# A change to a kernel

A Trainium2 kernel in raw Bass. Each change is traced through the code before it is run; then its result is given, and at the end why.

## The inputs

From the reference program:

~~~python
D_MODEL = 1024
BATCH = 1
SEQ = 512
DEPTH = 2
N_EVEN = (DEPTH + 1) // 2
N_ODD = DEPTH // 2
GDN_HEAD_DIM = 128
GDN_WIDTH = D_MODEL // 2
GDN_HEADS = GDN_WIDTH // GDN_HEAD_DIM
CONV_K = 4
CHUNK = 64
S5_WIDTH = D_MODEL - GDN_WIDTH
S5_GROUP = 16
S5_GROUPS = S5_WIDTH // S5_GROUP
S5_STATE = 64
SB_HEAD_DIM = 128
SB_HEADS = D_MODEL // SB_HEAD_DIM
QBLOCK = 128
FFN_HIDDEN = -(-8 * D_MODEL // (3 * 256)) * 256
EVEN_IN = 4 * GDN_WIDTH + 2 * GDN_HEADS + S5_WIDTH
NORM_EPS = 1e-6
kernel_name = "hybrid_gdn_s5_stickbreak_adaln"
~~~

The reference program's inputs, by name, type and shape:

~~~text
x: float32 [1, 512, 1024]
c: float32 [1, 1024]
ada_w: float32 [2, 1024, 6144]
ada_b: float32 [2, 6144]
norm_mix_w: float32 [2, 1024]
norm_ffn_w: float32 [2, 1024]
ffn_w_in: float32 [2, 1024, 5632]
ffn_w_out: float32 [2, 2816, 1024]
hy_w_in: float32 [1, 1024, 2568]
hy_conv_w: float32 [1, 4, 1536]
hy_a_log: float32 [1, 4]
hy_dt_bias: float32 [1, 4]
hy_head_norm_w: float32 [1, 128]
s5_lam_re: float32 [1, 32, 64]
s5_lam_im: float32 [1, 32, 64]
s5_log_dt: float32 [1, 32]
s5_b_re: float32 [1, 32, 64, 16]
s5_b_im: float32 [1, 32, 64, 16]
s5_c_re: float32 [1, 32, 16, 64]
s5_c_im: float32 [1, 32, 16, 64]
s5_d: float32 [1, 512]
s5_glu_w: float32 [1, 512, 512]
s5_glu_b: float32 [1, 512]
hy_w_out: float32 [1, 1024, 1024]
sb_w_in: float32 [1, 1024, 3072]
sb_w_out: float32 [1, 1024, 1024]
final_norm_w: float32 [1024]
~~~

## The kernel

This version passes the check below. Parts that the changes do not touch are left out, as marked.

~~~python
from contextlib import ExitStack
import numpy as np
import concourse.bass as bass
from concourse import mybir
F32 = mybir.dt.float32
F32R = mybir.dt.float32r
I32 = mybir.dt.int32
ALU = mybir.AluOpType
ACT = mybir.ActivationFunctionType
AX = mybir.AxisListType
P = 128
T = 512
D = 1024
KT = D // P
TT = T // P
F = 2816
W = 512
NH = 4
# ... lines 19 to 26 left out
B_U, B_QKV, B_Z, B_GLU, B_OUT0, B_FF0 = 0, 4, 16, 20, 24, 32
# ... lines 28 to 50 left out
def trunk(nc, x, c, ada_w, ada_b, norm_mix_w, norm_ffn_w, ffn_w_in, ffn_w_out, hy_w_in, hy_conv_w,
# ... lines 52 to 55 left out
    with ctx:
# ... lines 57 to 63 left out
        hn_hi = at("hn_hi", 64, [P, KT, T], F32R)
        hn_lo = at("hn_lo", 80, [P, KT, T], F32R)
# ... lines 66 to 100 left out
        ada0_acc = [at("ada0_acc0", 186, [P, 1024]), at("ada0_acc1", 194.5, [P, 1024])]
        conv = at("conv", 96, [P, 3, NH, T])
        z_act = at("z_act", 138, [P, NH, T])
        def gdn(name, offset):
            return at(name, offset, [P, NH, TT, P])
        kT, qT, bT = gdn("kT", 96), gdn("qT", 104), gdn("bT", 112)
        attnT, LT = gdn("attnT", 104), gdn("LT", 112)
        q_tok, k_tok, v_tok = gdn("q_tok", 120), gdn("k_tok", 128), gdn("v_tok", 64)
        kb_tok, qd_tok = gdn("kb_tok", 72), gdn("qd_tok", 80)
# ... lines 110 to 116 stand in the diff
        sb_qk = at("sb_qk", 144, [P, 2, 4, T])
        sb_v = at("sb_v", 160, [P, TT, 4, P])
        zb = [at("zb0", 168, [P, 1280]), at("zb1", 136, [P, 1280])]
        e_b = at("e_b", 173, [P, 1280])
        sp_hi, sp_lo = at("sp_hi", 178, [P, 1280], F32R), at("sp_lo", 183, [P, 1280], F32R)
        w_b = at("w_b", 112, [P, 1280])
# ... lines 123 to 130 left out
        ident, ones, triu, tril, below = (small(n, [P, P])
                                          for n in ("ident", "ones", "triu", "tril", "below"))
        bd16 = small("bd16", [P, P])
        level = [small(f"level{i}", [P, P]) for i in range(3)]
        tmp = [small(f"tmp{i}", [P, T]) for i in range(2)]
        S = at("S", 194.5, [P, NH, P])
# ... lines 137 to 139 left out
        vec_a, vec_b = at("vec_a", 202.5, [96, P]), at("vec_b", 203.0, [97, P])
        ba_row = at("ba_row", 202.5, [8, T])
        vb = small("vb", [P, 97])
        ada_bias = small("ada_bias", [P, 96])
# ... lines 144 to 162 left out
        banks = ctx.enter_context(nc.psum_tensor("banks", [P, 8, T], F32))
        bank = [banks[:, i, :] for i in range(8)]
# ... lines 165 to 172 left out
        x_in, vec_in, c_in, lam_in, bc_in, gdn_in = (sem(n) for n in (
# ... lines 174 to 176 left out
        vec_t, vec_ready, c_ready = sem("vectors_turned"), sem("vectors_ready"), sem("c_ready")
# ... lines 178 to 182 left out
        ada_used, mod_sum, mod_done = sem("ada_tiles_used"), sem("mod_summed"), sem("mod_ready")
# ... lines 184 to 213 left out
        dec_exp, dec_done, lt_done, dat_done, x0_done = (sem(n) for n in (
# ... lines 215 to 233 left out
        def wait_drained(eng, name, hd):
            q = GDN_AT[(name, hd)]
            eng.wait_ge(drained[q % 4], q // 4 + 1)
        def bc(ap, n):
            return ap.unsqueeze(2).to_broadcast([P, ap.shape[1], n])
        def perm(ap):
            return ap.rearrange("p (c j) -> p j c", j=SC)
        def ada_steps(eng, layer, n_f, body):
            if layer == 0:
                body(0, False)
                with eng.Fori(1, 5) as i:
# ... lines 245 to 247 left out
            else:
                with eng.Fori(0, n_f // 2) as i:
# ... lines 250 to 252 left out
        def _(sp):
            def load_slot(n, s, views, first=False):
                if not first:
                    sp.wait_ge(lo_done, n - 1)
                for dst, src in views:
                    sp.dma_start(dst, src).then_inc(raw_in[s], 16)
            def cols(wt, col, k=KT, width=256):
                def views(s):
                    half = k // 2
                    dst = raw[s][:, 0:k * width].rearrange("p (k m) -> p k m", k=k)
                    src = wt[:, bass.ds(col, width)].rearrange("(k p) m -> p k m", p=P)
                    return [(dst[:, 0:half, :], src[:, 0:half, :]), (dst[:, half:k, :], src[:, half:k, :])]
                return views
            def ada0_tile(part, t):
                n = 8 * part + t
                if n >= 18:
                    sp.wait_ge(ada_used, n - 1)
                src = ada_w[0].rearrange("(p t) n -> p t n", t=8)[:, t, part * D:(part + 1) * D]
                sp.dma_start(ada0_in[n % 2][:, :], src).then_inc(ada0_ld[n % 2], 16)
# ... lines 272 to 276 left out
            for g in range(4):
                if g == 3:
                    sp.wait_ge(ada_used, 4)
# ... lines 280 to 282 left out
                if g == 1:
                    load_slot(0, 0, cols(w, U0)(0), first=True)
            load_slot(1, 1, cols(w, U0 + 256)(1), first=True)
            for s in range(2):
                load_slot(2 + s, s, cols(w, 256 * s)(s))
            for t in range(4):
                sp.wait_ge(block_free, B_U + t + 1)
                sp.dma_start(u_dram[:, t * P:(t + 1) * P, :].rearrange("j p c -> p j c"),
                             u_perm[:, t, :, :]).then_inc(u_out, 16)
            sp.wait_ge(u_out, 64)
            sp.wait_ge(w_done, 8)
# ... lines 294 to 313 stand in the diff
                sp.dma_start(y_dram[i].rearrange("(g h) c -> h g c", h=GH),
                             u_rows[i * GH:(i + 1) * GH, :, :]).then_inc(y_out, 16)
            sp.wait_ge(y_out, 128)
            for t in range(4):
                sp.dma_start(y_s5[:, t, :, :],
# ... lines 319 to 321 left out
            for s in range(2):
                load_slot(10 + s, s, cols(s5_glu_w[0], 256 * s, k=4)(s))
            with sp.Fori(0, 2) as i:
                for s in range(2):
                    load_slot(12 + 2 * i + s, s, cols(hy_w_out[0], 512 * i + 256 * s)(s))
            def ffn(layer, slot):
                first = 0
                for half, n_f in enumerate(HALVES):
# ... lines 330 to 337 left out
                    with sp.Fori(0, n_f // 2) as i:
# ... lines 339 to 341 left out
                    with sp.Fori(0, 2) as i:
                        for s in range(4):
                            load_slot(slot + 4 * i + s, s % 2,
                                      cols(rows, 512 * i + 128 * s, k=n_f, width=P)(s % 2))
# ... lines 346 to 348 left out
            with sp.Fori(0, 2) as i:
                for pair in range(2):
                    for kind in range(3):
                        s = (3 * pair + kind) % 2
                        load_slot(54 + 6 * i + 3 * pair + kind, s,
                                  cols(sb_w_in[0], kind * D + 256 * pair + 512 * i)(s))
            with sp.Fori(0, 2) as i:
                for s in range(2):
                    load_slot(66 + 2 * i + s, s, cols(sb_w_out[0], 512 * i + 256 * s)(s))
# ... lines 358 to 364 left out
        def _(pe):
# ... lines 366 to 379 left out
            def four_blocks(slot, unit, rhs_hi, rhs_lo, k_tiles=KT, drained_units=3, first=False):
                for s in range(2):
                    slot_ready(slot + s)
                    for j in range(2):
                        r = 2 * s + j
                        if not first:
                            pe.wait_ge(block_free, unit + r - 3)
                        gemm(unit + r, r, s, j, rhs_hi, rhs_lo, k_tiles)
            def norm(n):
                pe.wait_ge(sq_added, 8 * (n + 1))
                for c_ in range(TT):
                    last = pe.matmul(bank[6][:, c_:c_ + 1], sq_sum[:, c_ * P:(c_ + 1) * P],
                                     ones[:, 0:1], start=True, stop=True)
                last.then_inc(ss_done, 1)
                pe.wait_ge(diag_done, n + 1)
# ... lines 395 to 411 stand in the diff
                if k >= 4:
                    pe.wait_ge(x_done, k - 3)
                for t in range(TT):
# ... lines 415 to 420 stand in the diff
                    last = pe.transpose(bank[4 + part][:, q * P:(q + 1) * P], c_raw[:, part, q, :],
# ... lines 422 to 428 stand in the diff
                pe.wait_ge(hn_done, k + 1)
                last = pass3(bank[5][0:8, :], w_ba_hi[:, k, :], w_ba_lo[:, k, :], hn_hi[:, k, :],
                             hn_lo[:, k, :], k == 0, k == KT - 1)
            last.then_inc(ba_rows, 1)
            four_blocks(0, B_U, hn_hi, hn_lo, first=True)
            pe.wait_ge(lam_done, 1)
            for n in range(18):
                row = (16 + n) if n < 16 else 12 + (n - 16)
                last = pe.transpose(bank[6][:, 16 * n:16 * n + 16], lam[:, row, :], ident[0:16, 0:16])
            last.then_inc(lam_t, 1)
            pe.wait_ge(ba_copied, 1)
            pe.wait_ge(mod_done, 1)
            for t in range(TT):
                last = pe.transpose(bank[7][:, 300 + 8 * t:308 + 8 * t], ba_row[:, t * P:(t + 1) * P],
                                    ident[0:8, 0:8])
            last.then_inc(ba_sum, 1)
            pe.wait_ge(wt_done, 2)
            for q in range(8):
# ... lines 447 to 450 left out
                for r in range(4):
                    i = 4 * (q % 4) + r
                    last = pe.transpose(bank[b][:, r * P:(r + 1) * P],
                                        src[:, i, :, :].rearrange("p j h -> p (j h)"), ident[:, :])
# ... lines 455 to 467 left out
                    o = bank[b][0:GH, r * P:(r + 1) * P]
                    pe.matmul(o, bb_re[rows, i, :], v_re[rows, i, 0:SC, :], start=True, stop=False)
                    last = pe.matmul(o, bb_im[rows, i, :], v_im[rows, i, 0:SC, :], start=False, stop=True)
                last.then_inc(k_sum, 1)
            pe.wait_ge(g_done, 1)
# ... lines 473 to 483 stand in the diff
                    b = 4 + 2 * part + hb
                    for r in range(8):
                        for par in range(2):
                            i = 8 * hb + r
                            last = pe.matmul(bank[b][64 * par:64 * par + 64, r * NC:(r + 1) * NC],
# ... lines 489 to 499 stand in the diff
                for r in range(8):
                    i, g = i0 + r, 2 * (i0 + r) + par
                    o = bank[4 + q][:, r * NC:(r + 1) * NC]
                    pe.matmul(o, m_in[:, g, :], u_rows[:, g, :], start=True, stop=False)
                    o = bank[4 + q][:, r * NC + 1:(r + 1) * NC]
                    pe.matmul(o, v_re[rows, i, 1:SC + 1, :], s_re[rows, i, 0:NC - 1],
                              start=False, stop=False)
                    last = pe.matmul(o, v_im[rows, i, 1:SC + 1, :], s_im[rows, i, 0:NC - 1],
                                     start=False, stop=True)
# ... lines 509 to 515 stand in the diff
                    pe.wait_ge(drained[q % 4], q // 4)
                for c_ in range(n):
                    last = f(bank[b][:, c_ * P:(c_ + 1) * P], c_)
                last.then_inc(gdn_done, 1)
            def turn(name, hd, src):
                product(name, hd, lambda o, c_: pe.transpose(o, src[:, hd, c_, :], ident[:, :]))
            def mul(name, hd, l, r):
                product(name, hd, lambda o, c_: pe.matmul(o, l[:, hd, c_, :], r[:, hd, c_, :],
                                                          start=True, stop=True))
            pe.wait_ge(silu_done, 12)
            pe.wait_ge(mod_done, 3)
            cv = conv[:, :, :, :].rearrange("p w h (c i) -> p w h c i", c=TT)
            for hd in range(NH):
                for w_, name in enumerate(("q", "k", "v")):
                    turn(name, hd, cv[:, w_])
            for hd in range(NH):
                pe.wait_ge(kn_done, hd + 1)
                turn("kT", hd, k_tok)
                pe.wait_ge(qn_done, hd + 1)
                turn("qT", hd, q_tok)
                pe.wait_ge(kb_done, hd + 1)
                turn("bT", hd, kb_tok)
            for hd in range(NH):
                product("gr", hd, lambda o, c_: pe.matmul(
                    o, g_log[:, c_, hd:hd + 1].to_broadcast([P, P]), triu[:, :], start=True, stop=True))
            for hd in range(NH):
                wait_drained(pe, "qT", hd)
                wait_drained(pe, "kT", hd)
                mul("at", hd, kT, qT)
            for hd in range(NH):
                wait_drained(pe, "bT", hd)
                mul("lt", hd, kT, bT)
# ... lines 548 to 558 stand in the diff
                mul("d2", hd, DaT, Da)
                mul("d2t", hd, Da, DaT)
            for hd in range(NH):
                wait_drained(pe, "d2t", hd)
                pe.wait_ge(x0_done, hd + 1)
                mul("x1", hd, DbT, X)
            for hd in range(NH):
                wait_drained(pe, "d2", hd)
                mul("d4", hd, DbT, Db)
                mul("d4t", hd, Db, DbT)
            for hd in range(NH):
                wait_drained(pe, "d4t", hd)
                wait_drained(pe, "x1", hd)
                mul("x2", hd, DaT, X)
            for hd in range(NH):
                wait_drained(pe, "d4", hd)
                mul("d8t", hd, Da, DaT)
            for hd in range(NH):
                wait_drained(pe, "d8t", hd)
                wait_drained(pe, "x2", hd)
                mul("x3", hd, DbT, X)
            for hd in range(NH):
                wait_drained(pe, "x3", hd)
                turn("xt", hd, X)
            for lv in range(3):
                for hd in range(NH):
                    wait_drained(pe, "xt" if lv == 0 else f"xc{lv - 1}", hd)
                    mul(f"z{lv}", hd, LT, X)
# ... lines 587 to 603 left out
            for c_ in range(TT):
                for hd in range(NH):
# ... lines 606 to 611 left out
                    else:
                        wait_drained(pe, f"s{c_ - 1}", hd)
                        product(f"ws{c_}", hd, lambda o, _: pe.matmul(
# ... lines 615 to 617 left out
                for hd in range(NH):
# ... lines 619 to 624 left out
                    else:
                        product(f"s{c_}", hd, lambda o, _: pe.matmul(
                            o, kd_tok[:, hd, c_, :], vn[:, hd, c_, :], start=True, stop=True), n=1)
            for hd in range(NH):
                pe.wait_ge(on_done, hd + 1)
                turn("oT", hd, o_n)
# ... lines 631 to 634 left out
            with pe.Fori(0, 2) as i:
# ... lines 636 to 648 left out
            def ffn(layer, slot, unit, n):
                for half, n_f in enumerate(HALVES):
                    with pe.Fori(0, n_f // 2) as i:
                        for s in range(2):
                            slot_ready(slot + 2 * i + s)
                            for two in range(2):
# ... lines 655 to 658 left out
                                for k in range(KT):
                                    if r == 0:
                                        pe.wait_ge(hn_done, 8 * n + k + 1)
                                    last = pass3(bank[r][:, :], mh[:, k, two, :], ml[:, k, two, :],
                                                 hn_hi[:, k, :], hn_lo[:, k, :], k == 0, k == KT - 1)
                                last.then_inc(block_done, 1)
# ... lines 665 to 671 stand in the diff
                            slot_ready(slot + 4 * i + s)
                            pe.wait_ge(block_free, unit + 8 * i + 2 * s - 3)
                            gemm(0, s, s % 2, 0, ff_hi, ff_lo, n_f, P, units=2)
                    slot, unit = slot + 8, unit + 16
            ffn(0, 16, B_FF0, 1)
            norm(2)
            pe.wait_ge(cons_r, 1)
            def project(p_, m):
# ... lines 680 to 686 left out
                if kind < 2:
                    for k in range(KT):
                        if p_ == 0 and m == 0:
                            pe.wait_ge(hn_done, 16 + k + 1)
                        last = pass3(bank[7 - j][:, :], mh[:, k, j * P:(j + 1) * P],
                                     ml[:, k, j * P:(j + 1) * P], hn_hi[:, k, :], hn_lo[:, k, :],
                                     k == 0, k == KT - 1)
                else:
                    for tt in range(2):
                        t0 = (2 * j + tt) * P
                        for k in range(KT):
                            last = pass3(bank[7 - j][:, tt * 256:(tt + 1) * 256],
                                         hn_hi[:, k, t0:t0 + P], hn_lo[:, k, t0:t0 + P],
# ... lines 700 to 781 left out
            for k in range(KT):
# ... lines 783 to 785 left out
                for t in range(TT):
                    last = pe.transpose(bank[k % 4][:, t * P:(t + 1) * P],
                                        tmp[k % 2][:, t * P:(t + 1) * P], ident[:, :])
                last.then_inc(fin_t, 1)
        @block.scalar
        def _(act):
# ... lines 792 to 802 left out
            act.dma_start(vec_b[CONV:CONV + 48, :], hy_conv_w[0].rearrange("j (b p) -> (j b) p", p=P))\
               .then_inc(vec_in, 16)
            act.dma_start(vec_b[NMIX:NMIX + 16, :], norm_mix_w.rearrange("l (k p) -> (l k) p", p=P))\
               .then_inc(vec_in, 16)
            act.dma_start(vec_b[NFFN:NFFN + 16, :], norm_ffn_w.rearrange("l (k p) -> (l k) p", p=P))\
               .then_inc(vec_in, 16)
            act.dma_start(vec_b[NFIN:NFIN + 8, :], final_norm_w.rearrange("(k p) -> k p", p=P))\
               .then_inc(vec_in, 16)
            act.dma_start(vec_b[S5D:S5D + 4, :], s5_d[0].rearrange("(k p) -> k p", p=P)).then_inc(vec_in, 16)
            act.dma_start(vec_b[GLUB:GLUB + 4, :], s5_glu_b[0].rearrange("(k p) -> k p", p=P))\
               .then_inc(vec_in, 16)
            act.dma_start(vec_b[HNW:HNW + 1, :], hy_head_norm_w).then_inc(vec_in, 16)
            act.dma_start(vec_a[:, :], ada_b.rearrange("l (k p) -> (l k) p", p=P)).then_inc(vec_in, 16)
# ... lines 816 to 853 left out
            def norm_hi(n, shift):
                for k in range(KT):
                    act.wait_ge(h_scaled, 8 * n + k + 1)
                    act.activation(hn_hi[:, k, :], tmp[k % 2][:, :], ACT.Identity,
# ... lines 858 to 912 left out
            for i in range(3):
                def tap(r):
                    act.wait_ge(block_done, B_QKV + 4 * i + r + 1)
                    w3 = vb[:, CONV + 36 + r + 4 * i:CONV + 37 + r + 4 * i]
                    act.activation(conv[:, i, r, :], bank[r], ACT.Identity, scale=w3).then_inc(conv_tap, 1)
                def silu(r):
                    act.wait_ge(block_free, B_QKV + 4 * i + r + 1)
# ... lines 920 to 969 left out
            for r in range(4):
                if r >= 2:
                    act.wait_ge(glu_mul, r - 1)
                act.activation(tmp[r % 2][:, :], bank[r], ACT.Sigmoid,
                               bias=vb[:, GLUB + r:GLUB + r + 1]).then_inc(block_free, 1)
# ... lines 975 to 979 left out
            for hd in range(NH):
                drain("d2", hd, Db)
                drain("d2t", hd, DbT)
            for hd in range(NH):
                drain("d4", hd, Da)
            for hd in range(NH):
                drain("d8t", hd, DbT)
# ... lines 987 to 1002 left out
            def residual_blocks(unit, slot, n):
                with act.Fori(0, 2) as i:
# ... lines 1005 to 1010 left out
            def ffn(layer, slot, unit, n):
                act.preload_act_table(ACT.Silu)
                hidden = FT * layer
                for half, n_f in enumerate(HALVES):
                    with act.Fori(0, n_f // 2) as i:
# ... lines 1016 to 1024 left out
                    final = layer == 1 and half == 1
                    def body(i, last=False):
                        for s in range(4):
                            if not (last and s >= 2):
                                hi_at(slot + 2 + s, i, 4, s % 2, n_f * P if s < 2 else 2048)
                            if half == 1:
# ... lines 1031 to 1034 left out
                    else:
                        with act.Fori(0, 2) as i:
# ... lines 1037 to 1040 left out
            act.activation(ident_r[:, :], ident[:, :], ACT.Copy)
# ... lines 1042 to 1109 left out
        def _(dve):
# ... lines 1111 to 1117 left out
            MUL, ADD, SUB, MAX, MIN = ALU.mult, ALU.add, ALU.subtract, ALU.max, ALU.min
# ... lines 1119 to 1123 left out
            dt_bc = lam[:, 14, 0:2].unsqueeze(2).to_broadcast([16, 2, GP])
# ... lines 1125 to 1129 left out
            step(TS(L(4), L(4), ROUND, None, SUB))
# ... lines 1131 to 1139 left out
            step(TS(L(4), L(4), ROUND, None, SUB))
            step(STT(L(5), L(4), -PI_1, L(3), MUL, ADD))
            step(STT(L(5), L(4), -PI_2, L(5), MUL, ADD))
            step(STT(L(5), L(4), -PI_3, L(5), MUL, ADD))
            step(TS(L(8), L(5), -PI_BELOW, PI_BELOW, MAX, MIN))
            step(TS(L(7), L(5), float(np.pi / 2), None, ADD))
# ... lines 1146 to 1154 stand in the diff
                if n == 0:
                    dve.wait_ge(c_ready, 1)
                if t == 0 and part % 2 == 0 and part > 0:
                    dve.wait_ge(mod_sum, part // 2)
                if n < 16:
                    dve.wait_ge(first_ld[n // 4], 16)
                    src = ada_first[n // 4][:, n % 4, :]
                else:
                    dve.wait_ge(ada0_ld[n % 2], 16 * (n // 2 - 7))
                    src = ada0_in[n % 2][:, :]
                if t == 0:
                    TS(acc[:, :], src, c_act[:, t:t + 1], None, MUL).then_inc(ada_used, 1)
                else:
                    dve.wait_ge(ada_used, n)
                    STT(acc[:, :], src, c_act[:, t:t + 1], acc[:, :], MUL, ADD)\
                        .then_inc(ada_used, 1)
            def mod_parts(n, part, parts=2):
                dve.wait_ge(mod_sum, n + 1)
                c_ = slice(8 * part, 8 * (part + parts))
                TTO(mod[:, c_], bank[7][:, c_], ada_bias[:, c_], ADD).then_inc(mod_done, 1)
# ... lines 1175 to 1177 left out
            def lo(n, s, width=2048):
                dve.wait_ge(hi_done, n + 1)
                TTO(wlo[s][:, 0:width], raw[s][:, 0:width], whi[s][:, 0:width].bitcast(F32), SUB)\
                    .then_inc(lo_done, 1)
            def norm_diag(n):
                dve.wait_ge(sd_done, n + 1)
                step(dve.reciprocal(rstd[:, :], rstd[:, :]))
                for c_ in range(TT):
                    last = TS(diag[:, c_, :], ident[:, :], rstd[:, c_:c_ + 1], None, MUL)
                last.then_inc(diag_done, 1)
            def norm_apply(n, scale_w, shift):
                if n < 4:
                    dve.memset(sq_sum[:, :], 0.0)
                    dve.wait_ge(mod_done, (1, 3, 4, 5)[n])
                    step(STT(n_scale[:, :], mod[:, shift + 8:shift + 16], 1.0, vb[:, scale_w:scale_w + 8],
                             ADD, MUL))
                dve.wait_ge(rb_done, n + 1)
                def scaled(k):
                    if n == 4:
                        if k >= 2:
                            dve.wait_ge(fin_t, k - 1)
                        w_ = vb[:, scale_w + k:scale_w + k + 1]
# ... lines 1200 to 1204 left out
                def rest(k):
                    dve.wait_ge(hi_norm, 8 * n + k + 1)
                    STT(hn_lo[:, k, :], tmp[k % 2][:, :], mod[:, shift + k:shift + k + 1],
                        hn_hi[:, k, :].bitcast(F32), ADD, SUB).then_inc(hn_done, 1)
# ... lines 1209 to 1211 left out
                        rest(k - 1)
                if n < 4:
                    rest(KT - 1)
            def norm(n, scale_w, shift):
                norm_diag(n)
                norm_apply(n, scale_w, shift)
# ... lines 1218 to 1223 stand in the diff
                for t in range(8):
                    ada0_tile(part, t)
                lo(part, part)
            mod_parts(0, 0)
            norm_apply(0, NMIX, 0)
# ... lines 1229 to 1235 left out
            step(TS(L(5), L(16), 1.0, None, SUB))
            step(TTO(L(7), L(5), L(0), MUL))
            step(TTO(L(8), L(24), L(1), MUL))
            step(TTO(L(7), L(7), L(8), ADD))
            step(TTO(L(12), L(7), L(9), MUL))
            step(TTO(L(7), L(24), L(0), MUL))
# ... lines 1242 to 1248 stand in the diff
                bi = lam[:, 24 + by:25 + by, :].to_broadcast([16, n, P])
                dr, di = lam[:, 16 + dst:16 + dst + n, :], lam[:, 24 + dst:24 + dst + n, :]
                t0 = lam[:, 0:n, :]
                step(TTO(t0, ai, bi, MUL))
                step(TTO(dr, ar, br, MUL))
                step(TTO(dr, dr, t0, SUB))
# ... lines 1255 to 1262 left out
            f_re = f_co[:, 0, :].unsqueeze(2).to_broadcast([P, PAIRS, GH])
            f_im = f_co[:, 1, :].unsqueeze(2).to_broadcast([P, PAIRS, GH])
            t0 = bb_t[:, :, :]
            step(TTO(t0, b_im[:, :, :], f_im, MUL))
            step(TTO(bb_re[:, :, :], b_re[:, :, :], f_re, MUL))
            step(TTO(bb_re[:, :, :], bb_re[:, :, :], t0, SUB))
# ... lines 1269 to 1275 stand in the diff
            dve.wait_ge(pw0_done, 1)
            dve.wait_ge(bb_done, 1)
            for part, (a_, b_, dst, op) in enumerate(((pr, pi, wt_re, SUB), (pi, pr, wt_im, ADD))):
                if part:
                    dve.wait_ge(wt_done, 1)
                for half in range(2):
                    ii = slice(8 * half, 8 * half + 8)
                    def b4(x_):
                        return x_[:, ii, :].unsqueeze(2).to_broadcast([P, 8, SC, GH])
                    def p4(x_):
                        return x_[:, ii, :].unsqueeze(3).to_broadcast([P, 8, SC, GH])
# ... lines 1287 to 1291 left out
                    if half == 0:
                        step(last)
                last.then_inc(wt_done, 1)
            dve.wait_ge(ba_sum, 1)
            step(dve.tensor_copy(ba[:, :, :], bank[7][:, 300:332].rearrange("p (c n) -> p c n", c=TT)))
            dve.wait_ge(gdn_in, 32)
            dve.wait_ge(neg_a_done, 1)
            a4 = ba[:, :, NH:2 * NH]
# ... lines 1300 to 1305 stand in the diff
                neg_a[:, :].unsqueeze(1).to_broadcast([P, TT, NH]), MUL, MUL).then_inc(g_done, 1)
            for t in range(8):
                ada0_tile(2, t)
            dve.wait_ge(gc_sum, 1)
            step(dve.tensor_copy(gc[:, :, :], bank[7][:, 340:356].rearrange("p (c n) -> p c n", c=TT)))
# ... lines 1311 to 1319 stand in the diff
                    for s in range(1, 4):
                        w_ = CONV + 12 * (3 - s) + 4 * i + r
                        d_ = conv[:, i, r, s:T]
                        last = STT(d_, bank[r][:, 0:T - s], vb[:, w_:w_ + 1], d_, MUL, ADD)
                        if s < 3:
                            step(last)
                    last.then_inc(block_free, 1)
                    if r == 1:
# ... lines 1328 to 1336 stand in the diff
            def product(name, hd):
                q, b, _ = gp(name, hd)
                dve.wait_ge(gdn_done, q + 1)
                return bank[b].rearrange("p (c i) -> p c i", c=TT), drained[q % 4]
            for hd in range(NH):
                for w_ in range(2):
                    dve.wait_ge(qk_sq, 2 * hd + w_ + 1)
                    dve.tensor_reduce(qk_ss[:, w_, hd, :], tmp[w_][:, :].rearrange("p (c i) -> p c i", c=TT),
                                      AX.X, ADD).then_inc(qk_red, 1)
# ... lines 1346 to 1359 left out
            for hd in range(NH):
                src, free = product("gr", hd)
                dve.wait_ge(kd_done, hd + 1)
                wait_drained(dve, "kT", hd)
                for c_ in range(TT):
                    last = TS(dec[:, hd, c_, :], src[:, c_, :], gc[:, c_, hd:hd + 1], 0.0, SUB, MIN)
                last.then_inc(free, 1)
            for name, done, dst in (("at", dec_done, attnT), ("lt", dec_done, LT)):
                for hd in range(NH):
# ... lines 1369 to 1374 stand in the diff
                last = STT(y_s5[:, r, :, :], u_again[:, r, :, :], vb[:, S5D + r:S5D + r + 1],
                           y_s5[:, r, :, :], MUL, ADD)
            last.then_inc(y_du, 1)
            dve.wait_ge(ys_hi_done, 1)
            TTO(ys_lo[:, :, :], y_s5[:, :, :, :].rearrange("p k j c -> p k (j c)"),
                ys_hi[:, :, :].bitcast(F32), SUB).then_inc(ys_done, 1)
            for r in range(4):
                dve.wait_ge(block_free, B_GLU + r + 1)
                TTO(y_s5[:, r, :, :], y_s5[:, r, :, :], tmp[r % 2][:, :].rearrange("p (j c) -> p j c", j=SC),
                    MUL).then_inc(glu_mul, 1)
            for r in range(4):
                dve.wait_ge(glu_hi, r + 1)
                TTO(perm(ys_lo[:, r, :]), y_s5[:, r, :, :], perm(ys_hi[:, r, :].bitcast(F32)), SUB)\
# ... lines 1388 to 1400 stand in the diff
                    TTO(dst[:, hd, :, :], dst[:, hd, :, :], src, op).then_inc(free, 1)
            onto("x1", X, ADD)
            for hd in range(NH):
                src, free = product("d4t", hd)
                dve.tensor_copy(DaT[:, hd, :, :], src).then_inc(free, 1)
            onto("x2", X, ADD)
            onto("x3", X, ADD)
            for lv in range(3):
                for hd in range(NH):
                    src, free = product(f"z{lv}", hd)
                    TTO(Z[:, hd, :, :], src, level[lv][:, :].unsqueeze(1).to_broadcast([P, TT, P]), MUL)\
                        .then_inc(free, 1)
                if lv < 2:
                    onto(f"xc{lv}", X, SUB)
                onto(f"xtc{lv}", XT, SUB)
            for c_ in range(TT):
                if c_ > 0:
                    for hd in range(NH):
                        q, b, _ = gp(f"ws{c_}", hd)
                        dve.wait_ge(gdn_done, q + 1)
                        TTO(vn[:, hd, c_, :], vn[:, hd, c_, :], bank[b][:, 0:P], SUB).then_inc(drained[q % 4], 1)
# ... lines 1422 to 1430 left out
            for hd in range(NH):
                dve.wait_ge(o_sq_done, hd + 1)
                dve.tensor_reduce(o_ss[:, hd, :], tmp_o[hd % 2][:, :].rearrange("p (c i) -> p c i", c=TT),
                                  AX.X, ADD).then_inc(o_red, 1)
# ... lines 1435 to 1439 left out
            for hd in range(NH):
                q, b, _ = gp("oT", hd)
                dve.wait_ge(gdn_done, q + 1)
                STT(o_z[:, hd, :], bank[b], vb[:, HNW:HNW + 1], z_act[:, hd, :], MUL, MUL).then_inc(oz_done, 1)
            for hd in range(NH):
                dve.wait_ge(mo_hi_done, hd + 1)
                TTO(mo_lo[:, hd, :], o_z[:, hd, :], mo_hi[:, hd, :].bitcast(F32), SUB).then_inc(mo_done, 1)
# ... lines 1447 to 1450 left out
            def residual_blocks(unit, slot, n, gate, banks_of=(0, 1, 2, 3)):
                with dve.Fori(0, 2) as i:
                    for r in range(4):
                        m = 4 * i + r
                        residual(unit + 4 * i + r + 1, banks_of[r], gate, m)
                        if r % 2:
                            lo(slot + 2 + r // 2 + 2 * i, r // 2)
# ... lines 1458 to 1460 left out
            def ffn(layer, slot, unit, n, gate):
                hidden = FT * layer
                for half, n_f in enumerate(HALVES):
                    if layer == 0:
                        if half == 1:
                            dve.wait_ge(mod_sum, 4)
                        step(dve.memset(ada1_acc[:, :], 0.0))
                    def hidden_tiles(i, with_ada):
                        for s in range(2):
# ... lines 1470 to 1474 left out
                            lo(slot + 2 + 2 * i + s, s)
                            dve.wait_ge(ff_hi_done, m + 1)
                            TTO(ff_lo[:, 2 * i + s, :], tmp[1][:, :], ff_hi[:, 2 * i + s, :].bitcast(F32), SUB)\
                                .then_inc(block_free, 2)
                            if with_ada:
                                dve.wait_ge(ada1_ld[s], 64 * half + 16 * i)
                                dve.wait_ge(ada_used, 46 + 8 * half + s + 2 * i)
                                STT(ada1_acc[:, :], ada1_in[s][:, :], c_act[:, bass.ds(i * 2 + (s - 2), 1)],
                                    ada1_acc[:, :], MUL, ADD).then_inc(ada_used, 1)
                    ada_steps(dve, layer, n_f, hidden_tiles)
                    slot, unit, hidden = slot + n_f, unit + 2 * n_f, hidden + n_f
                    if layer == 0:
                        mod_parts(3 + half, 6 + 3 * half, 3)
                    def body(i, last=False):
                        for s in range(4):
                            m = 4 * i + s
                            residual(unit + 8 * i + 2 * s + 2, s, gate, m, units=2)
                            if not (last and s >= 2):
                                lo(slot + 2 + s + 4 * i, s % 2, n_f * P if s < 2 else 2048)
                            if half == 1:
                                add_square(n + 1, m)
                    if layer == 1 and half == 1:
                        body(0)
                        body(1, True)
                    else:
                        with dve.Fori(0, 2) as i:
# ... lines 1501 to 1511 left out
            def softplus_lo(hd):
                dve.wait_ge(sb_hi, hd + 1)
                TTO(sp_lo[:, :], e_b[:, :], sp_hi[:, :].bitcast(F32), SUB).then_inc(sb_lo, 1)
            def exponents(hd):
# ... lines 1516 to 1518 left out
                TTO(w_b[:, :], zb[hd % 2][:, :], flat[:, 3 * T:3 * T + 1280], SUB).then_inc(sb_w, 1)
            def out_lo(hd):
                dve.wait_ge(sbo_hi, hd + 1)
                TTO(ff_lo[:, hd, :], bank[hd % 2], ff_hi[:, hd, :].bitcast(F32), SUB).then_inc(sbo_done, 1)
            def next_lo(p_, kind):
                if p_ < 4:
                    n = 56 + 3 * p_ + kind
                    lo(n, n % 2)
# ... lines 1527 to 1546 left out
        def _(pool):
# ... lines 1548 to 1552 left out
            MUL, ADD, SUB = ALU.mult, ALU.add, ALU.subtract
# ... lines 1554 to 1559 left out
            step(pool.memset(ident[:, :], 0.0))
            select(ident[:, :], [[-1, P]], 0, 1, ALU.not_equal, 1.0).then_inc(consts, 1)
            pool.memset(below[:, :], 0.0)
            for m_ in (triu, tril, bd16, level[0], level[1]):
# ... lines 1564 to 1568 left out
            for m_, w_ in ((bd16, 16), (level[0], 32), (level[1], 64)):
# ... lines 1570 to 1572 left out
            step(pool.tensor_tensor(level[2][:, :], ones[:, :], level[1][:, :], SUB))
            step(pool.tensor_tensor(level[1][:, :], level[1][:, :], level[0][:, :], SUB))
            step(pool.tensor_tensor(level[0][:, :], level[0][:, :], bd16[:, :], SUB))
# ... lines 1576 to 1583 left out
            for part, src in enumerate((s5_c_re, s5_c_im)):
                rows = src[0].rearrange("(q g) h p -> (g h) q p", q=4)
                for two in range(2):
                    pool.dma_start(c_raw[:, part, :, 64 * two:64 * two + 64], rows).then_inc(bc_in, 16)
            pool.dma_start(w_ba[:, :, :], hy_w_in[0][:, 4 * W:4 * W + 8].rearrange("(k p) n -> p k n", p=P))\
                .then_inc(ba_in, 16)
            pool.dma_start(neg_a[:, :], hy_a_log.to_broadcast([P, NH]))\
                .then_inc(gdn_in, 16)
            pool.dma_start(dt_b[:, :], hy_dt_bias.to_broadcast([P, NH])).then_inc(gdn_in, 16)
            pool.wait_ge(c_done, 1)
            pool.wait_ge(pw_done, 1)
            def c4(x_):
                return x_[:, :, :].unsqueeze(2).to_broadcast([P, PAIRS, SC + 1, GH])
            def p4(x_):
                return x_[:, :, :].rearrange("p k i -> p i k").unsqueeze(3).to_broadcast([P, PAIRS, SC + 1, GH])
# ... lines 1599 to 1612 left out
            for src, by, dst, n in ((0, 0, 1, 1), (0, 1, 2, 2), (0, 3, 4, 4)):
                ar, ai = q_pw[:, 0, src:src + n, :], q_pw[:, 1, src:src + n, :]
                br = q_pw[:, 0, by:by + 1, :].to_broadcast([P, n, PAIRS])
                bi = q_pw[:, 1, by:by + 1, :].to_broadcast([P, n, PAIRS])
# ... lines 1617 to 1619 left out
                step(pool.tensor_tensor(dr, dr, q_t[:, 0:n, :], SUB))
# ... lines 1621 to 1627 left out
            def advance(dr, di, sr, si, cr, ci, shape, extra=None):
# ... lines 1629 to 1636 left out
                step(tt(ta, ta, tb, SUB), extra)
# ... lines 1638 to 1646 left out
            c1r = q_pw[:, 0, 0, :].unsqueeze(2).to_broadcast([P, PAIRS, 8])
            c1i = q_pw[:, 1, 0, :].unsqueeze(2).to_broadcast([P, PAIRS, 8])
# ... lines 1649 to 1655 left out
            advance(xr[:, :, 1:8, 0:7], xi[:, :, 1:8, 0:7],
                    xr[:, :, 0:7, 7].unsqueeze(3).to_broadcast(shape4),
                    xi[:, :, 0:7, 7].unsqueeze(3).to_broadcast(shape4),
                    q_pw[:, 0, 0:7, :].rearrange("p s i -> p i s").unsqueeze(2).to_broadcast(shape4),
                    q_pw[:, 1, 0:7, :].rearrange("p s i -> p i s").unsqueeze(2).to_broadcast(shape4),
# ... lines 1661 to 1674 left out
            for hd in range(NH):
                wait_drained(pool, "lt", hd)
                select(LT[:, hd, :, :], [[0, TT], [1, P]], -1, -1).then_inc(lt_done, 1)
                wait_drained(pool, "dT", hd)
                pool.wait_ge(lt_done, hd + 1)
                pool.tensor_tensor(DaT[:, hd, :, :], LT[:, hd, :, :],
                                   bd16[:, :].unsqueeze(1).to_broadcast([P, TT, P]), MUL).then_inc(dat_done, 1)
            for half in range(2):
                with pool.Fori(1, 5) as i:
                    for s in range(2):
                        pool.wait_ge(ada_used, 45 + 8 * half + s + 2 * i)
                        pool.wait_ge(block_done, B_FF0)
                        src = ada_w[1].rearrange("(p t) n -> p (t n)", t=8)[
                            :, bass.ds(i * (2 * 6 * D) + (s - 2) * 6 * D + half * 3 * D, 3 * D)]
# ... lines 1689 to 1707 left out
~~~

## The check

Each version is built for the chip and then run in the instruction-level simulator with its race detector on. The run must end, and the outputs must be finite and agree with the reference within bounds. A version can fail by a data race, a semaphore race, a deadlock, NaN or inf, wrong values, a read of memory that it has not written, or a refusal by the build. The simulator fills memory that was never written with NaN and refuses most reads of bytes that still belong to an earlier tile. The race detector takes semaphore waits and drains, with what follows from them, as order. Queue order serves between TensorE's matmuls and transposes, except in the row-tile case below; on another engine it does not order a compute instruction's write after an earlier compute instruction's read, whatever the distance. It also counts as data races, when nothing orders them, two engines on one PSUM bank and 32-partition quadrant, reads included; two matmuls from different row tiles of one tiling mode into one bank and quadrant; and two Pool instructions in which different Q7 cores both read or both write the same 16 partitions, the cores being counted from each operand's start partition. A wait on an engine's compute instruction covers its earlier compute instructions. Most reads of SBUF or PSUM bytes last written under another tensor's name are refused, padding included.

## Change 1, to the kernel above

~~~diff
--- before.py
+++ after.py
@@ -110,7 +110,7 @@
         kd_tok, rk_tok = gdn("kd_tok", 88), gdn("rk_tok", 146)
         qdT, dec = gdn("qdT", 120), gdn("dec", 128)
         Da, DaT, Db, DbT, X = (gdn(n, o) for n, o in (("Da", 72), ("DaT", 80), ("Db", 96),
-                                                      ("DbT", 128), ("X", 162)))
+                                                      ("DbT", 128), ("X", 178)))
         XT, Z, vn, wT = gdn("XT", 72), gdn("Z", 96), gdn("vn", 64), gdn("wT", 146)
         o_n, o_z = gdn("o_n", 72), at("o_z", 80, [P, NH, T])
         mo_hi, mo_lo = at("mo_hi", 96, [P, NH, T], F32R), at("mo_lo", 112, [P, NH, T], F32R)
@@ -294,20 +294,25 @@
             for j in range(SC):
                 sp.dma_start(u_rows[j * GH:(j + 1) * GH, :, :],
                              u_dram[j].rearrange("(g h) c -> h g c", h=GH)).then_inc(u_in, 16)
-            for part in range(2, 4):
-                for t in range(8):
-                    ada0_tile(part, t)
+            for t in range(8):
+                ada0_tile(2, t)
             sp.wait_ge(k_done, 8)
             for j in range(1, SC):
                 sp.dma_start(m_in[j * GH:(j + 1) * GH, :, j * GH:P],
                              m_in[0:GH, :, 0:P - j * GH]).then_inc(m_done, 16)
             for n in range(4, 8):
                 load_slot(n, n % 2, cols(w, 256 * (n - 2))(n % 2))
-                for t in range(4):
-                    i = 4 * (n - 4) + t
-                    ada0_tile(4 + i // 8, i % 8)
-            load_slot(8, 0, cols(w, 256 * 6)(0))
-            load_slot(9, 1, cols(w, 256 * 7)(1))
+                if n < 6:
+                    for t in range(4):
+                        ada0_tile(3, 4 * (n - 4) + t)
+            for n in range(8, 10):
+                for t in ((0, 1), (2, 3, 4, 5))[n - 8]:
+                    ada0_tile(4, t)
+                load_slot(n, n % 2, cols(w, 256 * (n - 2))(n % 2))
+            for t in (6, 7):
+                ada0_tile(4, t)
+            for t in range(8):
+                ada0_tile(5, t)
             for i in range(SC):
                 if i == 0:
                     sp.wait_ge(y_done, 4)
@@ -395,17 +400,14 @@
                 pe.matmul(bank[6][:, :], ones[:, :], diag[:, :, :].rearrange("p c i -> p (c i)"),
                           start=True, stop=True).then_inc(rb_done, 1)
             def mod_parts(part, accs, n_used):
-                pe.wait_ge(ada_used, n_used)
                 for n, acc in enumerate(accs):
+                    pe.wait_ge(ada_used, n_used[n])
                     for k in range(KT):
                         m = 8 * (part + n) + k
                         last = pe.matmul(bank[7][:, m:m + 1], acc[:, k * P:(k + 1) * P], ones[:, 0:1],
                                          start=True, stop=True)
                 last.then_inc(mod_sum, 1)
             pe.wait_ge(consts, 1)
-            pe.wait_ge(vec_in, 16 * 8)
-            pe.transpose(bank[7][:, 96:192], vec_a[:, :], ident[0:96, 0:96])
-            pe.transpose(bank[7][:, 192:289], vec_b[:, :], ident[0:97, 0:97]).then_inc(vec_t, 1)
             pe.wait_ge(x_in, 16 * TT)
             for k in range(KT):
                 b = k % 4
@@ -415,6 +417,9 @@
                     last = pe.transpose(bank[b][:, t * P:(t + 1) * P], x_tok[:, t, k * P:(k + 1) * P],
                                         ident[:, :])
                 last.then_inc(x_t, 1)
+            pe.wait_ge(vec_in, 16 * 8)
+            pe.transpose(bank[7][:, 96:192], vec_a[:, :], ident[0:96, 0:96])
+            pe.transpose(bank[7][:, 192:289], vec_b[:, :], ident[0:97, 0:97]).then_inc(vec_t, 1)
             pe.wait_ge(bc_in, 16 * 8)
             for part in range(2):
                 for q in range(4):
@@ -422,7 +427,7 @@
                                         ident[:, :])
             last.then_inc(c_t, 1)
             norm(0)
-            mod_parts(0, ada0_acc, 16)
+            mod_parts(0, ada0_acc, (8, 16))
             pe.wait_ge(c_done, 1)
             pe.wait_ge(ba_split, 2)
             for k in range(KT):
@@ -473,11 +478,9 @@
             gl = g_log[:, :, :].rearrange("p c h -> p (c h)")
             pe.matmul(bank[7][:, 340:356], triu[:, :], gl, start=True, stop=True)
             pe.matmul(bank[7][:, 356:372], ones[:, :], gl, start=True, stop=True).then_inc(gc_sum, 1)
-            mod_parts(2, ada0_acc, 32)
             pe.wait_ge(w_done, 8)
             pe.wait_ge(k_done, 8)
             pe.wait_ge(gc_diff, 1)
-            pe.wait_ge(mod_done, 2)
             pe.wait_ge(u_in, 16 * SC)
             for part in range(2):
                 for hb in range(2):
@@ -489,11 +492,14 @@
                                              w_in[:, part, i, 64 * par:64 * par + 64],
                                              u_rows[:, 2 * i + par, :], start=True, stop=True)
                     last.then_inc(p_sum, 1)
-            with pe.Fori(0, 3) as i:
+            with pe.Fori(0, 2) as i:
                 four_blocks(2 + 2 * i, B_QKV + 4 * i, hn_hi, hn_lo)
+            mod_parts(2, ada0_acc, (24, 32))
+            four_blocks(6, B_QKV + 8, hn_hi, hn_lo)
             pe.wait_ge(p_done, 4)
             pe.wait_ge(scan_done, 1)
             pe.wait_ge(m_done, 16 * (SC - 1))
+            pe.wait_ge(mod_done, 2)
             for q in range(4):
                 par, i0 = q // 2, 8 * (q % 2)
                 rows = slice(64 * par, 64 * par + 64)
@@ -509,7 +515,7 @@
                 last.then_inc(y_sum, 1)
             four_blocks(8, B_Z, hn_hi, hn_lo)
             pe.wait_ge(y_done, 4)
-            mod_parts(4, ada0_acc, 48)
+            mod_parts(4, ada0_acc, (40, 48))
             def product(name, hd, f, n=TT):
                 q, b, _ = gp(name, hd)
                 if q >= 4:
@@ -548,11 +554,11 @@
             for hd in range(NH):
                 pe.wait_ge(qd_done, hd + 1)
                 turn("dT", hd, qd_tok)
+            for hd in range(NH):
+                pe.wait_ge(lt_done, hd + 1)
+                turn("l", hd, LT)
             pe.wait_ge(ys_done, 1)
             four_blocks(10, B_GLU, ys_hi, ys_lo, k_tiles=4)
-            for hd in range(NH):
-                pe.wait_ge(lt_done, hd + 1)
-                turn("l", hd, LT)
             for hd in range(NH):
                 pe.wait_ge(dat_done, hd + 1)
                 wait_drained(pe, "l", hd)
@@ -665,7 +671,7 @@
                     slot, unit = slot + n_f, unit + 2 * n_f
                     if layer == 0:
                         mod_parts(6 + 3 * half, [ada1_acc[:, r * D:(r + 1) * D] for r in range(3)],
-                                  56 + 8 * half)
+                                  [56 + 8 * half] * 3)
                     pe.wait_ge(block_free, unit)
                     with pe.Fori(0, 2) as i:
                         for s in range(4):
@@ -1146,9 +1152,6 @@
             step(TS(L(9), L(7), PI_BELOW, TWO_PI, ALU.is_gt, MUL))
             step(TTO(L(7), L(7), L(9), SUB))
             TS(L(7), L(7), -PI_BELOW, PI_BELOW, MAX, MIN).then_inc(lam_exp, 1)
-            dve.wait_ge(vec_t, 1)
-            dve.tensor_copy(ada_bias[:, :], bank[7][:, 96:192])
-            dve.tensor_copy(vb[:, :], bank[7][:, 192:289]).then_inc(vec_ready, 1)
             def ada0_tile(part, t):
                 n = 8 * part + t
                 acc = ada0_acc[part % 2]
@@ -1218,6 +1221,9 @@
             for k in range(KT):
                 add_square(0, k)
             norm_diag(0)
+            dve.wait_ge(vec_t, 1)
+            dve.tensor_copy(ada_bias[:, :], bank[7][:, 96:192])
+            dve.tensor_copy(vb[:, :], bank[7][:, 192:289]).then_inc(vec_ready, 1)
             dve.wait_ge(ba_split, 1)
             TTO(w_ba_lo[:, :, :], w_ba[:, :, :], w_ba_hi[:, :, :].bitcast(F32), SUB).then_inc(ba_split, 1)
             for part in range(2):
@@ -1242,7 +1248,6 @@
             step(TTO(L(8), L(5), L(1), MUL))
             step(TTO(L(7), L(7), L(8), SUB))
             step(TTO(L(13), L(7), L(9), MUL))
-            lo(2, 0)
             for src, by, dst, n in ((0, 0, 1, 1), (0, 1, 2, 2), (0, 3, 4, 4)):
                 ar, ai = lam[:, 16 + src:16 + src + n, :], lam[:, 24 + src:24 + src + n, :]
                 br = lam[:, 16 + by:17 + by, :].to_broadcast([16, n, P])
@@ -1269,7 +1274,6 @@
             step(TTO(t0, b_re[:, :, :], f_im, MUL))
             step(TTO(bb_im[:, :, :], b_im[:, :, :], f_re, MUL))
             TTO(bb_im[:, :, :], bb_im[:, :, :], t0, ADD).then_inc(bb_done, 1)
-            lo(3, 1)
             pr = pw_re[:, 0:SC, :][:, ::-1, :].rearrange("p k i -> p i k")
             pi = pw_im[:, 0:SC, :][:, ::-1, :].rearrange("p k i -> p i k")
             dve.wait_ge(c_t, 1)
@@ -1300,6 +1304,8 @@
             step(TTO(a4, a4, dt_b[:, :].unsqueeze(1).to_broadcast([P, TT, NH]), ADD))
             step(TS(g_t[0][:, :, :], a4, -1.0, None, MUL))
             TTO(g_t[0][:, :, :], g_t[0][:, :, :], a4, MAX).then_inc(g_abs, 1)
+            lo(2, 0)
+            lo(3, 1)
             dve.wait_ge(g_ln, 1)
             step(STT(g_t[1][:, :, :], a4, 0.0, g_t[0][:, :, :], MAX, ADD))
             STT(g_log[:, :, :], g_t[1][:, :, :], -1.0,
@@ -1311,9 +1317,6 @@
             dve.tensor_copy(s_fac[:, :, :], bank[7][:, 356:372].rearrange("p (c n) -> p c n", c=TT))
             TTO(k_fac[:, :, :], bank[7][:, 356:372].rearrange("p (c n) -> p c n", c=TT), gc[:, :, :], SUB)\
                 .then_inc(gc_diff, 1)
-            for t in range(8):
-                ada0_tile(3, t)
-            mod_parts(1, 2)
             for i in range(3):
                 for r in range(4):
                     dve.wait_ge(conv_tap, 4 * i + r + 1)
@@ -1328,9 +1331,13 @@
                         lo(4 + 2 * i, 0)
                     if r == 3:
                         lo(5 + 2 * i, 1)
-                    if i < 2:
-                        ada0_tile(4 + i, 2 * r)
-                        ada0_tile(4 + i, 2 * r + 1)
+                    if i != 1:
+                        ada0_tile(3 + i // 2, 2 * r)
+                        ada0_tile(3 + i // 2, 2 * r + 1)
+                if i == 1:
+                    mod_parts(1, 2)
+            for t in range(8):
+                ada0_tile(5, t)
             lo(10, 0, 1024)
             lo(11, 1, 1024)
             mod_parts(2, 4)
@@ -1369,6 +1376,13 @@
                     src, free = product(name, hd)
                     dve.wait_ge(done, hd + 1)
                     TTO(dst[:, hd, :, :], src, dec[:, hd, :, :], MUL).then_inc(free, 1)
+            for hd in range(NH):
+                src, free = product("l", hd)
+                TTO(Da[:, hd, :, :], src, bd16[:, :].unsqueeze(1).to_broadcast([P, TT, P]), MUL)\
+                    .then_inc(free, 1)
+                wait_drained(dve, "l", hd)
+                TTO(X[:, hd, :, :], ident[:, :].unsqueeze(1).to_broadcast([P, TT, P]), Da[:, hd, :, :], SUB)\
+                    .then_inc(x0_done, 1)
             dve.wait_ge(y_in, 64)
             dve.wait_ge(u2_in, 64)
             for r in range(4):
@@ -1388,13 +1402,6 @@
                     .then_inc(mix_s5, 1)
             lo(12, 0)
             lo(13, 1)
-            for hd in range(NH):
-                src, free = product("l", hd)
-                TTO(Da[:, hd, :, :], src, bd16[:, :].unsqueeze(1).to_broadcast([P, TT, P]), MUL)\
-                    .then_inc(free, 1)
-                wait_drained(dve, "l", hd)
-                TTO(X[:, hd, :, :], ident[:, :].unsqueeze(1).to_broadcast([P, TT, P]), Da[:, hd, :, :], SUB)\
-                    .then_inc(x0_done, 1)
             def onto(name, dst, op):
                 for hd in range(NH):
                     src, free = product(name, hd)
~~~

### Trace

1. Hunks in order.
- X moves from offset 162 to 178. Shape [P,4,4,128] fp32 is 8 KiB, so it spans 178 to 186.
- SP: ada0 loads are re-spread among load_slot 4..9; semaphores ada_used, lo_done, ada0_ld.
- PE mod_parts: one ada_used wait per accumulator, placed before that accumulator's matmuls into bank 7.
- PE: the vec_a and vec_b transposes into bank[7][:, 96:289] move after the x transposes.
- PE: mod_parts(0) waits (8, 16).
- PE: mod_parts(2) and the mod_done 2 wait leave the place before p_sum.
- PE: the QKV loop becomes 2 trips, then mod_parts(2, (24, 32)), then four_blocks(6); mod_done 2 is waited on before the y matmuls.
- PE: mod_parts(4) waits (40, 48).
- PE: turn "l" moves before the GLU blocks.
- PE ffn: n_used becomes a list of three equal values.
- DVE: the bank 7 copies into ada_bias and vb move after norm_diag(0).
- DVE: lo(2), lo(3) move after g_abs.
- DVE: ada parts 3, 4 and mod_parts(1, 2) are re-spread over the conv loop, and part 5 goes behind it.
- DVE: the "l" drain into Da and X moves before the y_in wait.

2. Placement of X. 178 to 186 ends where ada0_acc0 begins at 186. It overlaps sp_hi (178 to 183) and sp_lo (183 to 188), which are layer-1 tensors. X is first written under its own name by `TTO(X..., ident, Da, SUB)` before x0_done, and PE reads it only after `wait_ge(x0_done, hd + 1)`. Other tenants of 178 to 186 are declared in lines left out.

3. Bank 7 at the start. The new mod_parts(0) does `pe.wait_ge(ada_used, 8)` and then writes bank[7][:, 0:8]. DVE reads bank[7][:, 96:289] in two copies, now placed before the ada0_tile loop. Is the read ordered before the write? ada_used reaches 8 from ada0_tile(0, 7), a later DVE instruction, and a wait on an engine's compute instruction covers its earlier compute instructions. In the other direction the copies wait on vec_t. The vec_t increment is on the second transpose, so both are covered. This closes.

4. Cycle check at the start. norm_diag(0) on DVE needs sd_done, which follows PE's ss_done in norm(0). The vec transposes precede norm(0) on PE and their own wait is on vec_in from ACT DMAs, so vec_t is already raised when DVE reaches it. vb is read in norm_apply(0), after the copy on the same engine and after the mod_done wait. No consumer of vec_ready is printed.

5. Accumulators under split waits. At ada_used 8, PE reads acc0 while DVE builds acc1 in tiles 8..15; the buffers are disjoint (186 and 194.5). acc0 is rewritten at part 2, t 0, after `wait_ge(mod_sum, 1)`, which comes from the last matmul. Part 4 waits mod_sum 2, and part 3 and 5 follow those waits on DVE. During matmuls at ada_used 8..16, DVE runs ada tiles and lo(0), lo(1), which touch SBUF only. DVE's bank 7 read in mod_parts(0, 0) waits mod_sum 1. No conflict here.

6. mod_parts(2) in its new place. PE has waited gc_diff 1 before p_sum, so DVE's reads of columns 340:372 are done. The p_sum matmuls use b = 4 + 2*part + hb, so part 1, hb 1 writes bank 7, all 512 columns (r*NC for r 0..7), partitions 0:64 and 64:128. Before the change, mod_parts(2) came ahead of these, with mod_done 2 closing DVE's read. Now PE writes bank[7][:, 16:32] after them. The waits between p_sum and this write are those of four_blocks(2), four_blocks(4) (slot_ready, block_free) and ada_used 24, 32. `pe.wait_ge(p_done, 4)` comes only after four_blocks(6). Is the drain of bank 7, which raises p_done, ordered before the write?

7. The drain is not on DVE: the printed DVE lines from gc_diff through the conv loop contain no p_sum wait. GpSimd cannot touch PSUM, as the Trainium skill's "PSUM — Partial Sum Buffer" states. That leaves ACT, in lines 858 to 912, left out, which stand before its conv loop at 913. Chain test: PE in four_blocks(4, B_QKV + 4 = 8) waits `block_free >= unit + r - 3`, 5 for r 0 and 8 for r 3. Values 5..8 come from DVE's conv step i 0, each after `wait_ge(conv_tap, r + 1)`, raised by ACT's tap. A wait on the tap covers ACT's earlier compute instructions. So a p drain in ACT's program before the conv loop is ordered before mod_parts(2). ada_used 32 also follows those conv steps. Its exact position is not printed; the printed order supports closure. Start flags: start=True on column matmuls clears bits only, and each column is a single matmul.

8. After mod_parts(2). DVE's mod_parts(1, 2) runs after i 1, waits mod_sum 2 and reads bank[7][:, 16:32]. PE meanwhile runs four_blocks(6) on banks r 0..3. The y matmuls write bank 4+q, including 7, after the new `wait_ge(mod_done, 2)`. Closed by that line.

9. Deadlock, SP against DVE. SP order: part 2, k_done 8, slot 4 (lo_done 3), tiles 24..27, slot 5 (lo_done 4), 28..31, slot 6 (5), slot 7 (6), 32, 33, slot 8 (7), 34..37, slot 9 (8), 38, 39, 40..47. DVE order: lo 2, lo 3, part 2, then i 0: tiles 24, 25; lo 4, 26, 27; 28, 29; lo 5, 30, 31. Then i 1: lo 6, lo 7, mod 1. Then i 2: 32, 33; lo 8, 34, 35; 36, 37; lo 9, 38, 39; then 40..47.
- Tile 28 needs slot 5 issued: lo_done 4 was raised early.
- SP's tile 31 waits ada_used 30 (r 2); slot 6 is needed by lo 6 at i 1, later.
- lo 8 needs slot 8, behind tile 33 (ada_used 32, met at the end of i 0) and lo_done 7 (lo 6).
- lo 9 needs slot 9, behind tile 37 (ada_used 36, met at i 2, r 1) and lo_done 8.
- ada0_ld counts 16*(n//2 - 7) keep n order: 16 gives 16, 47 gives 256.
No cycle forms. PE needs ada_used 32 after block 11; DVE reaches it with blocks 4..7 only.

10. lo(2), lo(3) now precede the g_ln wait. They need hi_done 3, 4 from ACT and slots 2, 3 (lo_done 1, 2, met). PE first needs them at four_blocks(2), after g_done. ACT's hi(2), hi(3) served earlier lo calls in the old order, so they cannot depend on anything DVE does after this point.

11. The "l" product. PE: after dT, waits lt_done from Pool, which waits the "lt" drain on DVE; product numbering is unchanged because GLU blocks are not products. DVE drains "l" directly after "lt", before y_in. PE's turn needs drained slots of dT, whose drain line is left out; Pool's second lt_done also waits dT. Da at 72 overwrites kb_tok: its readers are turn bT, covered by gdn_done, and lines left out. Whether Da or X overlap y_s5, u_again or ys tensors, still live now, rests on declarations left out. The move of X fits such an overlap at 162.

12. Weighing. No printed line shows a certain fault. The riskiest new access is PE's write to bank[7][:, 16:32] ahead of p_done; the block_free wait fed by conv_tap closes it, and `pe.wait_ge(mod_done, 2)` closes the later overwrite. The earlier Da and X writes are the remaining possible race. The version is expected to pass.

Verdict before the run: it passes the check (chance of passing: 66 in 100).

### Result

The version passed the check.

## Why change 1 passed

A near version failed with a data race:

~~~text
PsumBankConflict: PSUM bank conflict (core 0): PE WRITE(banks) and the earlier DVE READ(banks) both use PSUM bank 7, partitions 0-31, and nothing orders them: the earlier instruction is DVE instruction #193 and engine PE is only synchronized with DVE instructions through #192.
Prior Instruction I-7184 : DVE TensorTensor wait:S[mod_summed]>=2 out=[dt.float32@mod_166_set+16:[[96, 128], [1, 16]]] in=[dt.float32@banks_set+3600:[[4096, 128], [1, 16]], dt.float32@ada_bias_165_set+16:[[96, 128], [1, 16]]] op=AluOpType.add  update:S[mod_ready]++1
[cut]
~~~

From that version to this one:

~~~diff
--- before.py
+++ after.py
@@ -500,4 +500,5 @@
             pe.wait_ge(scan_done, 1)
             pe.wait_ge(m_done, 16 * (SC - 1))
+            pe.wait_ge(mod_done, 2)
             for q in range(4):
                 par, i0 = q // 2, 8 * (q % 2)
~~~

Bank 7 is the tightest place. The change moves `mod_parts(2, ada0_acc, (24, 32))` behind the QKV loop and removes the old `pe.wait_ge(mod_done, 2)` before p_sum. DVE's `mod_parts(1, 2)` now reads `bank[7][:, 16:32]` after conv step i 1, and the y matmuls later write `bank[4 + q]`, bank 7 at q 3.

The rule is stated by the check and by the Trainium skill, "PSUM — Partial Sum Buffer": two engines on one bank and quadrant need a semaphore order, even at different columns. The re-added `pe.wait_ge(mod_done, 2)` gives it, since that DVE read raises mod_done to 2.

The near version lacks this line. Its message names I-7184, a DVE add waiting on `mod_summed>=2` and reading `banks_set+3600`, which is 7*512+16, over 16 columns. PE is synchronized through #192 and the read is #193. The last `block_free` wait in `four_blocks(6, B_QKV + 8)` is 12+3-3 = 12, raised by conv step i 1, r 3, before the read. Only `lo(7, 1)` stands between that step and the read, so #192 is that instruction; the wait that reaches it is not printed, and `slot_ready(7)`, whose body is left out, fits. The PE instruction is cut from the message; the first printed writes to bank 7 after the place of the missing wait are the q 3 matmuls. On a chip the skill gives a collision error or wrong data (not run).

The trace in hindsight. Step 8 decided it: it named the read of `bank[7][:, 16:32]` and closed it with `wait_ge(mod_done, 2)`, the line the near version lacks. Steps 2, 4, 7, 10 and 11 rested on left-out lines: step 7 placed the p_done drain on ACT by elimination, step 10 inferred ACT's hi order, and step 11 guessed why X left 162. The pass settles these for the simulator: the write of `mod_parts(2)` ahead of `p_done`, the earlier Da and X writes and the SP order raised no race or deadlock. Step 12 ranked the p_done access riskiest; the near version broke at the mod_done one.

To carry over. When a PSUM write and its reader on another engine are moved later, find the next TensorE write to that bank, including computed indices such as `bank[4 + q]`, and check that a wait on the reader's own semaphore, or on a later compute instruction of that engine, made directly or through a chain of another engine's waits, stands before it.
